# A change to a kernel

A Trainium2 kernel in raw Bass. Each change is traced through the code before it is run; then its result is given, and at the end why.

## The inputs

From the reference program:

~~~python
D_MODEL = 1024
BATCH = 1
SEQ = 2048
DEPTH = 1
D_MIX = D_MODEL
D_MLSTM = D_MIX // 2
D_CONV = D_MIX - D_MLSTM
N_MLSTM_HEADS = 4
HEAD_DIM = D_MLSTM // N_MLSTM_HEADS
CONV_WIDTH = 3
CHUNK = 128
N_EXPERTS = 16
N_GROUPS = 4
EXPERTS_PER_GROUP = N_EXPERTS // N_GROUPS
TOP_K = 2
D_FF_EXPERT = D_MODEL // 2
EXPERT_BLOCK = 128
LN_EPS = 1e-5
ALPHA = (2 * DEPTH) ** 0.25
BETA = (8 * DEPTH) ** -0.25
OFF_Q = 0
OFF_K = OFF_Q + D_MLSTM
OFF_V = OFF_K + D_MLSTM
OFF_O = OFF_V + D_MLSTM
OFF_I = OFF_O + D_MLSTM
OFF_F = OFF_I + N_MLSTM_HEADS
OFF_B = OFF_F + N_MLSTM_HEADS
OFF_C = OFF_B + D_CONV
OFF_X = OFF_C + D_CONV
P_IN = OFF_X + D_CONV
kernel_name = "hybrid_mlstm_shortconv_grouped_moe_deepnorm"
_drawn_inputs = setup_inputs
def setup_inputs(seed: int = 0) -> dict:
    key = jax.random.key(seed)
    ks = jax.random.split(key, 16)
    f32 = jnp.float32
    x = jax.random.normal(ks[0], (BATCH, SEQ, D_MODEL), f32)
    col_scale = jnp.ones((P_IN,), f32).at[OFF_V:OFF_O].set(BETA).at[OFF_X:P_IN].set(BETA)
    w_in = jax.random.normal(ks[1], (DEPTH, D_MODEL, P_IN), f32) * (D_MODEL ** -0.5) * col_scale
    b_in = (0.02 * jax.random.normal(ks[2], (DEPTH, P_IN), f32)).at[:, OFF_F:OFF_B].add(
        jnp.linspace(3.0, 6.0, N_MLSTM_HEADS, dtype=f32))
    conv_w = jax.random.normal(ks[3], (DEPTH, CONV_WIDTH, D_CONV), f32) * (CONV_WIDTH ** -0.5)
    mh_norm_g = 1.0 + 0.02 * jax.random.normal(ks[4], (DEPTH, D_MLSTM), f32)
    w_out = jax.random.normal(ks[5], (DEPTH, D_MIX, D_MODEL), f32) * (D_MIX ** -0.5) * BETA
    ln_mix_g = 1.0 + 0.02 * jax.random.normal(ks[6], (DEPTH, D_MODEL), f32)
    ln_mix_b = 0.02 * jax.random.normal(ks[7], (DEPTH, D_MODEL), f32)
    router_w = jax.random.normal(ks[8], (D_MODEL, N_EXPERTS), f32) * (D_MODEL ** -0.5)
    router_b = 0.01 * jax.random.normal(ks[9], (N_EXPERTS,), f32)
    w_gate = jax.random.normal(ks[10], (DEPTH, N_EXPERTS, D_MODEL, D_FF_EXPERT), f32) * (D_MODEL ** -0.5)
    w_up = jax.random.normal(ks[11], (DEPTH, N_EXPERTS, D_MODEL, D_FF_EXPERT), f32) * (D_MODEL ** -0.5)
    w_down = jax.random.normal(ks[12], (DEPTH, N_EXPERTS, D_FF_EXPERT, D_MODEL), f32) * (D_FF_EXPERT ** -0.5) * BETA
    ln_moe_g = 1.0 + 0.02 * jax.random.normal(ks[13], (DEPTH, D_MODEL), f32)
    ln_moe_b = 0.02 * jax.random.normal(ks[14], (DEPTH, D_MODEL), f32)
    return {"x": x, "w_in": w_in, "b_in": b_in, "conv_w": conv_w, "mh_norm_g": mh_norm_g, "w_out": w_out,
            "ln_mix_g": ln_mix_g, "ln_mix_b": ln_mix_b, "router_w": router_w, "router_b": router_b,
            "w_gate": w_gate, "w_up": w_up, "w_down": w_down, "ln_moe_g": ln_moe_g, "ln_moe_b": ln_moe_b}
def setup_inputs(seed=0):
    import zlib
    import numpy as np
    out = dict(_drawn_inputs(seed))
    spreads = {}
    factors = {'mh_norm_g': 3.752, 'ln_moe_g': 2.744, 'ln_moe_b': 2.873}
    for name, (base, spread) in spreads.items():
        noise = np.random.default_rng([zlib.crc32(name.encode()), seed]).standard_normal(out[name].shape)
        drawn = base * np.exp(spread * noise) if base else spread * noise
        out[name] = __import__('jax').numpy.asarray(drawn.astype(out[name].dtype))
    for name, factor in factors.items():
        out[name] = (out[name] * factor).astype(out[name].dtype)
    return out
~~~

## The kernel

This version passes the check below. Parts that the changes do not touch are left out, as marked.

~~~python
import concourse.bass as bass
from concourse import mybir
from contextlib import ExitStack
P = 128
F32 = mybir.dt.float32
F32R = mybir.dt.float32r
BF16 = mybir.dt.bfloat16
I32 = mybir.dt.int32
ALU = mybir.AluOpType
ACT = mybir.ActivationFunctionType
AX_ = mybir.AxisListType
LN_EPS = 1e-5
BANK = 512
# ... lines 14 to 16 left out
CAP = 288
UT = CAP - 2 * P
COLS = 3
LIST_TILES = (5, 5, 5, 3)
# ... lines 21 to 27 left out
    def sem(name):
        return ctx.enter_context(nc.semaphore(f"{stage}_{name}"))
    return sb, ps, sem
def wait_apart(engine, carrier, sem, value):
    engine.wait_ge(sem, value)
    engine.sem_inc(carrier, 1)
class Kept:
    pass
class Order:
    def __init__(self, engine, sem, per_turn, before=0):
        self.engine, self.sem, self.per_turn, self.before, self.n = engine, sem, per_turn, before, 0
    def step(self, instruction):
        self.n += 1
        instruction.then_inc(self.sem, 1)
    def due(self, turn=0):
        return self.sem, turn * self.per_turn + self.before + self.n
    def wait(self, turn=0):
        self.engine.wait_ge(*self.due(turn))
# ... lines 46 to 48 left out
RT = 4
# ... lines 50 to 59 left out
    v.rows = a[:, 128:128 + 7 * RT].rearrange("p (k n) -> p k n", k=7)
# ... lines 61 to 74 left out
    tiles = S // P
# ... lines 76 to 96 left out
        own.step(pool.affine_select(out=keep.fold[:], in_=keep.fold[:], compare_op=ALU.not_equal, fill=1.0,
                                    base=-TW * k, pattern=[[-1, N_EXPERTS]], channel_multiplier=1))
    own.step(pool.affine_select(out=keep.before, in_=keep.ones, compare_op=ALU.is_gt, fill=0.0, base=0,
                                pattern=[[1, P]], channel_multiplier=-1))
# ... lines 101 to 107 left out
        ins = pe.transpose(v.banks[t % 2][c // 4][:, (c % 4) * P:(c % 4 + 1) * P], rows[:, c * P:(c + 1) * P],
                           keep.ident[:])
# ... lines 110 to 118 left out
        ins = pe.matmul(v.logits[k][strip * TW:(strip + 1) * TW].rearrange("p (t n) -> p t n", t=2),
                        keep.router_w[:, c], v.pairs[k][c], start=(c < STRIPS), stop=(c >= 8 - STRIPS))
# ... lines 121 to 127 left out
        ins = pe.matmul(v.fold[:, t * N_EXPERTS:(t + 1) * N_EXPERTS], v.partial[:, t * P:(t + 1) * P], keep.fold[:],
                        start=True, stop=True)
# ... lines 130 to 142 left out
        ins = pe.matmul(v.counts[:, W:W + E], keep.ones, v.both[:, t * E:(t + 1) * E], start=(t == 0),
                        stop=(t == RT - 1))
# ... lines 145 to 160 left out
    NE, G = N_EXPERTS, N_GROUPS
# ... lines 162 to 236 left out
    own.step(dve.scalar_tensor_tensor(out=w.tile, in0=w.rank, scalar=float(2 * P), in1=w.tile, op0=ALU.is_ge, op1=ALU.add))
# ... lines 238 to 240 left out
    own.step(dve.scalar_tensor_tensor(out=w.place, in0=w.tile, scalar=float(-P), in1=w.rank, op0=ALU.mult, op1=ALU.add))
# ... lines 242 to 247 left out
    for part, by in ((0, w.token), (1, w.high[:].bitcast(F32))):
# ... lines 249 to 255 left out
        ins = pe.matmul(out, w.place_oh[:, k], w.parts[:, k].rearrange("p a b -> p (a b)"), start=(k == 0),
                        stop=(k == 2 * RT - 1))
# ... lines 258 to 271 left out
def mixer(nc, keep, x, w_in, b_in, conv_w, mh_g, w_out, ln_g, ln_b, router_w, router_b, w_gate, w_up, w_down,
          x1_dram, acc_dram, rows_dram, n_groups, alpha):
    S, D = x.shape
    DM = w_out.shape[0] // 2
    NH = 4
    DH = DM // NH
    TAPS = conv_w.shape[0]
    GT = BANK
    NG = S // GT
    NT = GT // P
    KC = D // P
    KH = KC // 2
# ... lines 284 to 292 left out
    NB = 9
    ST = 2 * NB
# ... lines 295 to 318 left out
    ctx = ExitStack()
    with ctx:
        sb, ps, sem = tensors(nc, ctx, "mix")
        xTh, xTl = keep.xT[:, 0], keep.xT[:, 1]
        wh, wl = (sb(n, [P, 2, KH, BANK], F32R) for n in ("w_high", "w_low"))
# ... lines 324 to 326 left out
        wgr = sb("w_gates_raw", [P, KC, 2 * NH])
        GW = KC * NH
        assert GW == 32
        wg = sb("w_gates_split", [P, P + (KC - 1) * NH], F32R)
        gate_run = [wg[:, k * GW:(k + 1) * GW].rearrange("p (c n) -> p c n", c=KC) for k in range(4)]
# ... lines 332 to 335 left out
        CUR = keep.conv_or_residual
        CT = CUR[:, 0:NT * GT].rearrange("p (t n) -> p t n", t=NT)
        U = CUR[:, NT * GT:].rearrange("p (t n) -> p t n", t=NT)
        R = CUR[:, 0:NT * D].rearrange("p (t n) -> p t n", t=NT)
        lnb = keep.ln_bias
        halo = sb("u_halo", [P, NT, 2])
        XN = sb("x_rows", [P, 2, D])
        MB = XN[:].rearrange("p k n -> p (k n)").rearrange("p (h c n) -> p h c n", h=NH, c=NT)
        IG, FF, BR, CM = (sb(n, [NH, GT]) for n in ("row_i", "row_f", "row_b", "row_max"))
# ... lines 345 to 347 left out
        ROWS = sb("rows", [P, GT])
# ... lines 349 to 362 left out
        ident = keep.ident
# ... lines 364 to 372 left out
        acc = [ps(f"acc{t}", [P, BANK]) for t in range(NT)]
        aux = [ps(f"aux{t}", [P, BANK]) for t in range(4)]
# ... lines 375 to 408 left out
        consts_in = sem("consts_in")
        gates_w_in = sem("gates_w_in")
        consts_made = sem("consts_made")
        dve_consts = sem("dve_consts")
        gates_w_split = sem("gates_w_split")
# ... lines 414 to 417 left out
        x_in = [sem(f"x_rows_in{k}") for k in range(2)]
        xt_ps = sem("xT_in_psum")
        xt_h = sem("xT_high_ready")
        xt_done = sem("xT_ready")
# ... lines 422 to 444 left out
        state_done = sem("state_updated")
        y_ps = sem("yT_in_psum")
        yh_done = sem("yT_high_ready")
# ... lines 448 to 454 stand in the diff
        ln_done = sem("ln_normalised")
# ... lines 456 to 462 left out
        N_CONSTS = (6 + TAPS + 2 + 5) * 16
        def w_view(stage):
            b, half = stage // 2, stage % 2
# ... lines 466 to 470 left out
        block = ctx.enter_context(nc.Block())
        @block.sync
# ... lines 473 to 485 stand in the diff
            sp.dma_start(keep.bias_col[:], column(ln_b), allow_slow_non_contiguous=True).then_inc(consts_in, 16)
            for k in range(TAPS):
                sp.dma_start(cw[:, k, :], column(conv_w[k]), allow_slow_non_contiguous=True).then_inc(consts_in, 16)
            sp.dma_start(bi[:], b_in[OFF_I:OFF_F].rearrange("(h a) -> h a", a=1)).then_inc(consts_in, 16)
            sp.dma_start(bf[:], b_in[OFF_F:OFF_B].rearrange("(h a) -> h a", a=1)).then_inc(consts_in, 16)
            for dst, row in ((bv, b_in[2 * DM:3 * DM]), (bo, b_in[3 * DM:4 * DM]), (lng, ln_g), (lnb, ln_b)):
                sp.dma_start(dst[:], row.partition_broadcast(P)).then_inc(consts_in, 16)
            sp.wait_ge(router_zero, 1)
            sp.dma_start(keep.router_w[:, :, 0:N_EXPERTS], router_w.rearrange("(c p) n -> p c n", p=P))\
# ... lines 495 to 501 stand in the diff
                        sp.dma_start(rows_dram[0:NH], IG[:]).then_inc(max_out, 16)
                    if stage == 5:
                        sp.wait_ge(zero_out, 4 * 16)
                        sp.sem_inc(sp_idle, 1)
                        sp.wait_ge(max_out, (g + 1) * 16)
                        sp.dma_start(XN[:].rearrange("p k n -> p (k n)"),
                                     rows_dram[0:NH].rearrange("h n -> (h n)").partition_broadcast(P)).then_inc(max_in, 16)
                        sp.wait_ge(rows_done, g + 1)
                        sp.dma_start(rows_dram[NH:NH + 1, 0:NH * NT].rearrange("a (h c) -> (a h) c", h=NH), SPR[:])\
                          .then_inc(decay_out, 16)
                    if stage == 6:
                        sp.wait_ge(decay_out, (g + 1) * 16)
# ... lines 514 to 520 stand in the diff
            sp.wait_ge(acc_full, (NG - 1) * FULL + OUT0 * NT)
            load_gate_up(sp, keep, w_gate[0], w_up[0])
            sp.wait_ge(s1_ps, NG * NT)
            sp.sem_inc(sp_idle, 1)
            sp.wait_ge(num_ps, NG * NT)
            load_down(sp, keep, w_down[0])
            for t in range(NT):
                sp.wait_ge(v.x1_ready, (NG - 1) * NT + t + 1)
                row = (NG - 1) * GT + t * P
                sp.dma_start(x1_dram[row:row + P], R[:, t]).then_inc(keep.late_x1, 16)
# ... lines 531 to 587 left out
        def _(act):
            own = Order(act, act_own, 0)
            def split_stage(g, stage, after):
                n = g * ST + stage + after * ST
                use = g * NB + stage // 2 + after * NB
                act.wait_ge(raw_in[stage % 2], (use + 1) * 16)
                if stage % 2:
                    act.wait_ge(acc_full, g * FULL + stage // 2 * NT + after * FULL)
                else:
                    act.wait_ge(stage_used, use)
                act.activation(wh[:, stage % 2], raw[:, stage % 2], ACT.Copy).then_inc(split_h, 1)
# ... lines 599 to 614 left out
            def xt_tile(g, t, after):
                act.wait_ge(xt_ps, g * NT + t + 1 + after * NT)
                for k in range(2):
                    ins = act.activation(xTh[:, 4 * k:4 * k + 4, t * P:(t + 1) * P],
                                         aux[2 * (t % 2) + k][:].rearrange("p (c n) -> p c n", c=4), ACT.Copy)
                ins.then_inc(xt_h, 1)
# ... lines 621 to 627 left out
            def extra(g, what, c, routed):
# ... lines 629 to 658 left out
                if what == "X":
# ... lines 660 to 682 stand in the diff
                        own.wait(g)
# ... lines 684 to 755 left out
        def _(dve):
            own = Order(dve, dve_own, 0)
            def split_stage(g, stage, after):
                n = g * ST + stage + after * ST
                dve.wait_ge(split_h, n + 1)
                dve.tensor_tensor(wl[:, stage % 2], raw[:, stage % 2], wh[:, stage % 2].bitcast(F32),
                                  ALU.subtract).then_inc(split_l, 1)
# ... lines 763 to 817 left out
            def xt_tile(g, t, after):
                dve.wait_ge(xt_h, g * NT + t + 1 + after * NT)
                for k in range(2):
                    sl = (slice(None), slice(4 * k, 4 * k + 4), slice(t * P, (t + 1) * P))
                    ins = dve.tensor_tensor(xTl[sl], aux[2 * (t % 2) + k][:].rearrange("p (c n) -> p c n", c=4),
                                            xTh[sl].bitcast(F32), ALU.subtract)
                ins.then_inc(xt_done, 1)
            def extra(g, what, c):
# ... lines 826 to 832 left out
                if what == "Y" or (what == "S1" and c > 0):
# ... lines 834 to 836 left out
                    for h in range(NH):
                        sl = (slice(None), h, slice(cy * P, (cy + 1) * P))
# ... lines 839 to 875 left out
                if what == "S3":
# ... lines 877 to 883 left out
                    ins.then_inc(state_done, 1)
                if what == "X":
                    xt_tile(g, c, 1)
            dve.memset(wg[:].bitcast(F32), 0.0).then_inc(gates_w_split, 1)
# ... lines 888 to 895 left out
            dve.memset(CS[:], 0.0)
# ... lines 897 to 913 stand in the diff
                        extra(g, "Y", NT - 1)
                    if not final or stage + 1 < ST:
                        split_stage(g, (stage + 1) % ST, (stage + 1) // ST)
                    if final and stage + 1 == ST:
                        for t in range(NT):
# ... lines 919 to 922 left out
                            dve.scalar_tensor_tensor(out=R[:, t], in0=R[:, t], scalar=lmv[:, t, 0:1], in1=lng[:],
                                                     op0=ALU.subtract, op1=ALU.mult).then_inc(ln_gained, 1)
# ... lines 925 to 929 left out
                        def add_bias(t):
                            dve.wait_ge(v.turned, g * NT + t + 1)
                            dve.tensor_tensor(R[:, t], R[:, t], lnb[:], ALU.add).then_inc(v.x1_ready, 1)
# ... lines 933 to 939 left out
                        add_bias(3)
# ... lines 941 to 946 stand in the diff
                        own.step(dve.tensor_scalar(CM[:], aux[0][96:96 + NH], bf[:, 0:1], None, ALU.add))
                        own.step(dve.tensor_scalar(FF[:], aux[0][32:32 + NH], 1.0, None, ALU.mult))
                        own.wait(g)
                        dve.tensor_tensor(IG[:], aux[0][0:NH], BR[:], ALU.add)
# ... lines 951 to 971 left out
                    if stage == 2:
                        own.wait(g)
                        last = FF[:].rearrange("h (c n) -> h c n", c=NT)[:, :, P - 1]
# ... lines 975 to 1067 left out
        def _(pe):
# ... lines 1069 to 1072 left out
            def tile(g, stage, t):
                b, half, s = stage // 2, stage % 2, stage % 2
# ... lines 1075 to 1081 left out
                sh, sl = (yTh, yTl) if b >= OUT0 else (xTh, xTl)
                for k in range(KH):
                    kc = half * KH + k
                    first, last = kc == 0, kc == KC - 1
                    cols = slice(t * P, (t + 1) * P)
                    if b in BY_CHANNEL:
                        ins = three(acc[t][:], wh[:, s, k, cols], wl[:, s, k, cols], sh[:, kc], sl[:, kc], first, last)
                    else:
                        ins = three(acc[t][:], sh[:, kc, cols], sl[:, kc, cols], wh[:, s, k], wl[:, s, k], first, last)
                if half:
# ... lines 1092 to 1109 stand in the diff
                    ins = pe.transpose(aux[2 * (t % 2) + k // 4][:, (k % 4) * P:(k % 4 + 1) * P],
                                       rows[:, k * P:(k + 1) * P], ident[:])
                ins.then_inc(xt_ps, 1)
            def extra(g, what, c):
                cols = slice(c * P, (c + 1) * P)
                if what == "S1":
                    if c == 0:
                        pe.wait_ge(nat_done, g + 1)
                    else:
                        pe.wait_ge(num_done, g * NT + c)
                        pe.wait_ge(state_done, g * NT + c)
# ... lines 1121 to 1146 left out
                if what == "Y":
                    pe.wait_ge(y_done, g * NT + c + 1)
                    for h in range(NH):
# ... lines 1150 to 1168 stand in the diff
                        pe.wait_ge(rows_done, g + 1)
                        for c in range(NT):
                            ins = pe.transpose(aux[3][:, c * P:(c + 1) * P], ROWS[:, c * P:(c + 1) * P], ident[:])
# ... lines 1172 to 1174 left out
                    if stage == LAST_Y:
                        pe.wait_ge(yl_done, g * NT + NT - 1)
                    for t in range(NT):
# ... lines 1178 to 1183 stand in the diff
                            pe.wait_ge(keep.oh_done, g)
                            slot_sums(pe, keep, w, aux[0][:, 256:256 + 3 * COLS * N_EXPERTS])
                        if last and (stage, t) == (6, 0):
# ... lines 1187 to 1190 left out
                        if last and (stage, t) == (7, NT - 1):
                            pe.wait_ge(bias_taken, 1)
                            pe.sem_inc(pe_idle, 1)
# ... lines 1194 to 1230 left out
def load_gate_up(engine, keep, w_gate, w_up):
    half = keep.raw_gu.shape[2] // 2
# ... lines 1233 to 1237 left out
def load_down(engine, keep, w_down):
    src = w_down.rearrange("(c p) n -> p c n", p=P)
    half = keep.raw_dn.shape[1] // 2
# ... lines 1241 to 1243 left out
def experts(nc, keep, x1_dram, acc_dram, w_gate, w_up, w_down, ln_g, ln_b, out):
    S, D = out.shape
    NE, _, F = w_gate.shape
    KC = D // P
    FC = F // P
    RING = 3
    NPAIR = keep.pair_rank.shape[1]
    TILES = NPAIR // 2
    NCOL = COLS * NE
    QUARTERS = P // UT
    DQ = D // QUARTERS
    A, B, U = range(COLS)
    AT = (slice(0, P), slice(P, 2 * P), slice(2 * P, CAP))
# ... lines 1257 to 1265 left out
    RTILES = 3
# ... lines 1267 to 1272 left out
    NG = TILES // RT
    SLOT_STEPS = 15
    assert F == BANK and D == 2 * BANK and FC == 4
    ctx = ExitStack()
    with ctx:
        sb, ps, sem = tensors(nc, ctx, "moe")
        raw_gu, raw_dn = keep.raw_gu, keep.raw_dn
        wh, wl = (sb(n, [P, RING, KC, 2, P], F32R) for n in ("gate_up_high", "gate_up_low"))
        dh, dl = (sb(n, [P, FC, D], F32R) for n in ("down_high", "down_low"))
        with nc.sbuf_tensor("moe_slot_one_hots", [P, COLS * D], F32R) as OH:
            pass
        X = sb("x_rows", [P, COLS, D])
        xTh, xTl = (sb(n, [P, KC, CAP], F32R) for n in ("xT_high", "xT_low"))
# ... lines 1286 to 1288 left out
        Y = sb("y_rows", [P, 2, D])
        YU = sb("y_quarter_rows", [P, DQ])
# ... lines 1291 to 1294 left out
        done = keep.router_w[:].rearrange("p c n -> p (c n)")
        last = done[:, 0:2 * NE].rearrange("p (a e) -> p a e", a=2)
# ... lines 1297 to 1302 left out
        same = keep.places
# ... lines 1304 to 1318 left out
        R = [free[:, t * D:(t + 1) * D] for t in range(RTILES)] + [spare[:, COLS + t] for t in range(LIST_TILES[-1])]
# ... lines 1320 to 1324 left out
        py = [ps(f"y_psum{k}", [P, BANK]) for k in range(2)]
        pb = (pg[1], pu[1])
        px = [ps(f"xT_psum{k}", [P, BANK]) for k in range(2)]
# ... lines 1328 to 1331 left out
        gu_h, gu_l, gu_used = sem("gate_up_high_ready"), sem("gate_up_low_ready"), sem("gate_up_used")
# ... lines 1333 to 1336 left out
        x_in = [sem(f"x_rows_in{k}") for k in range(COLS)]
# ... lines 1338 to 1340 left out
        hh_done, hl_done = sem("hiddenT_high_ready"), sem("hiddenT_low_ready")
# ... lines 1342 to 1348 stand in the diff
        end_in = [sem(f"end_rows_in{k}") for k in range(COLS)]
# ... lines 1350 to 1353 left out
        ended, idle, rounds_known = sem("round_ended"), sem("wait_carrier"), sem("rounds_known")
        dve_own, dve_slots = sem("dve_own"), sem("dve_slots_own")
        N_ENGINES = 5
        def trips_wanted(engine, wanted, r):
            wait_apart(engine, idle, rounds_known, r + 1)
# ... lines 1359 to 1394 left out
        def _(pool):
# ... lines 1396 to 1406 left out
            def scatter(r, e, k):
# ... lines 1408 to 1410 left out
                if k == U:
                    wait_apart(pool, idle, yu_done, r * LAST + e + 1)
                    to, rows, index = quarter_rows, YU[:], last_i[:, e:e + 1]
# ... lines 1414 to 1496 left out
            def split_gu(r, n):
                e, f = n // FC, n % FC
                if e == NE:
                    return
                act.wait_ge(gu_in, r * (NE * 64) + (e + 1) * 64)
                if n >= RING:
                    act.wait_ge(gu_used, r * (NE * FC) + n - RING + 1)
                act.activation(wh[:, n % RING].rearrange("p c k n -> p k c n"),
                               raw_gu[:, :, :, f * P:(f + 1) * P], ACT.Copy).then_inc(gu_h, 1)
# ... lines 1506 to 1612 left out
                all_ended(act, r)
        @block.vector
# ... lines 1615 to 1629 stand in the diff
                for v in range(2):
                    dve.wait_ge(dn_h, r * (NE * 2) + 2 * e + v + 1)
                    s = slice(2 * v, 2 * v + 2)
                    dve.tensor_tensor(dl[:, s], raw_dn[:, s], dh[:, s].bitcast(F32), ALU.subtract).then_inc(dn_l, 1)
            def x_low(r, e, k, part):
# ... lines 1635 to 1638 left out
                sl = (slice(None), slice(part * n, (part + 1) * n), AT[k])
                dve.tensor_tensor(xTl[sl], xT_at[k][part][:, 0:n * ROWS[k]].rearrange("p (c n) -> p c n", c=n),
                                  xTh[sl].bitcast(F32), ALU.subtract).then_inc(xl_done, 1)
# ... lines 1642 to 1685 left out
            def rounds_needed(r):
# ... lines 1687 to 1718 left out
                dve.sem_inc(rounds_known, 1)
            def backs(r):
                c = COLS * LAST
                ends = ((A, tok[:, 2, c:c + 1]), (B, tok[:, 2, c + 1:c + 2]), (U, last[:, 0, LAST:]))
                for k, rows in ends:
                    ins = dve.scalar_tensor_tensor(out=back_f[:, k:k + 1], in0=keep.one_round[:], scalar=float(16 * S),
                                                   in1=rows, op0=ALU.mult, op1=ALU.add)
# ... lines 1726 to 1733 stand in the diff
                    own.wait(r)
# ... lines 1735 to 1813 left out
            def row_norm(r, e, first=0, end=RTILES):
# ... lines 1815 to 1819 left out
                for n, i in list(enumerate(BATCH[e]))[first:end]:
                    rows = R[row_tile(i)]
# ... lines 1822 to 1863 left out
            def end_norm(r, n, k):
                if k == U:
                    dve.wait_ge(quarters_in, r * (2 * QUARTERS * 16) + 2 * QUARTERS * 16)
# ... lines 1867 to 1874 left out
            dve.memset(eps[:], LN_EPS).then_inc(eps_made, 1)
# ... lines 1876 to 1895 stand in the diff
                    for part in range(PARTS[k]):
# ... lines 1897 to 1950 left out
        def _(pe):
            def three(out, ah, al, bh, bl, first, last):
                pe.matmul(out, ah, bh, start=first, stop=False)
                pe.matmul(out, ah, bl, start=False, stop=False)
                return pe.matmul(out, al, bh, start=False, stop=last)
            def turn_x(r, e, k):
                if e == NE:
                    return
# ... lines 1959 to 1966 stand in the diff
                    pe.wait_ge(hid_done, r * (NE * FC) + e * FC - 1)
                if k == U:
                    wait_apart(pe, idle, xl_done, r * (NE * X_OPS) + e * X_OPS + 1)
# ... lines 1970 to 1995 left out
            def down(r, e, k):
# ... lines 1997 to 2002 stand in the diff
                        if c % 2 == 0:
                            pe.wait_ge(dn_l, r * (NE * 2) + 2 * e + c // 2 + 1)
                    for q in range(2):
                        s = slice(q * BANK, (q + 1) * BANK)
# ... lines 2007 to 2023 left out
            with pe.Fori(0, wanted) as r:
                with pe.Fori(first, NG) as g:
                    n = r * NG + g
                    wait_apart(pe, idle, keep.s_added, n)
                    wait_apart(pe, idle, keep.oh_done, n + 1)
# ... lines 2029 to 2037 stand in the diff
                    for f in range(FC):
# ... lines 2039 to 2065 left out
def hybrid_layer(nc, x, w_in, b_in, conv_w, mh_g, w_out, ln_mix_g, ln_mix_b, router_w, router_b,
                 w_gate, w_up, w_down, ln_moe_g, ln_moe_b, out, alpha, n_groups):
    S, D = x.shape
    NE = router_w.shape[1]
    x1_dram = nc.dram_tensor("x1", [S, D], F32, kind="Internal").ap()
    acc_dram = nc.dram_tensor("gathered", [S + 4 * P, D], F32, kind="Internal").ap()
    rows_dram = nc.dram_tensor("rows", [8, BANK], F32, kind="Internal").ap()
    ctx = ExitStack()
    with ctx:
        sb, ps, sem = tensors(nc, ctx, "kept")
        keep = Kept()
        keep.ident = sb("identity", [P, P])
        keep.conv_or_residual = sb("conv_or_residual", [P, 4 * (2 * BANK + 2)])
        keep.ln_bias = sb("ln_bias", [P, D])
        keep.most_rounds = -(-S // CAP)
        keep.all_rounds = keep.most_rounds + -(-S // (LIST_TILES[-1] * P))
        tiles = S // P
        keep.pair_rank = sb("pair_rank", [P, 2 * tiles])
        keep.pair_col = sb("pair_column", [P, 2 * tiles])
        keep.pair_gate = sb("pair_gate", [P, 2 * tiles])
        keep.tokp1 = sb("token_plus_1", [P, tiles])
        keep.i128 = sb("iota_slot", [P, P])
        keep.icol = sb("iota_table_column", [P, COLS * NE])
        keep.rank = sb("expert_rank", [P, tiles * NE])
        keep.of_group = sb("of_group", [P, tiles, n_groups])
        keep.last_class = sb("of_last_expert", [P, tiles])
        keep.router_w = sb("router_w", [P, D // P, TW])
        keep.fold = sb("fold_tiles", [P, NE])
        keep.places = sb("places", [P, P])
        keep.before, keep.ones = (keep.places[:, k * P // 2:(k + 1) * P // 2].bitcast(BF16) for k in range(2))
        keep.group_weight, keep.expert_weight = sb("group_weight", [P, n_groups]), sb("expert_weight", [P, NE])
        keep.ecol = sb("expert_column", [P, NE])
        keep.running = sb("tokens_so_far", [P, NE])
        keep.bias_col = sb("ln_bias_column", [P, D // P])
# ... lines 2100 to 2102 left out
        keep.repeat = sb("repeat_rows", [UT, P])
        keep.rounds = sb("rounds", [1, 1], I32)
# ... lines 2105 to 2110 stand in the diff
        keep.qk = sb("queries_keys_or_down_raw", [P, w_down.shape[1] // P, D])
        keep.raw_dn = keep.qk
        keep.gu_in, keep.dn_in = sem("gate_up_raw_in"), sem("down_raw_in")
        keep.late_x1, keep.late_acc = sem("late_x1_stored"), sem("late_alpha_x1_stored")
        keep.x1_ready, keep.turned = sem("x1_ready"), sem("x1T_in_psum")
        keep.taken = [sem(f"x1T_half_taken{k}") for k in range(2)]
        keep.logits_ps, keep.partial_done, keep.logits_done = sem("logits_in_psum"), sem("partial_logits"), sem("folded")
        keep.centred, keep.expd, keep.chosen = sem("logits_centred"), sem("exp_ready"), sem("choices_ready")
        keep.counted, keep.ranked = sem("counts_in_psum"), sem("ranks_ready")
# ... lines 2120 to 2147 left out
~~~

## The check

Each version is built for the chip and then run in the instruction-level simulator with its race detector on. The run must end, and the outputs must be finite and agree with the reference within bounds. A version can fail by a data race, a semaphore race, a deadlock, NaN or inf, wrong values, a read of memory that it has not written, or a refusal by the build. The simulator fills memory that was never written with NaN and refuses most reads of bytes that still belong to an earlier tile. The race detector takes semaphore waits and drains, with what follows from them, as order. Queue order serves between TensorE's matmuls and transposes, except in the row-tile case below; on another engine it does not order a compute instruction's write after an earlier compute instruction's read, whatever the distance. It also counts as data races, when nothing orders them, two engines on one PSUM bank and 32-partition quadrant, reads included; two matmuls from different row tiles of one tiling mode into one bank and quadrant; and two Pool instructions in which different Q7 cores both read or both write the same 16 partitions, the cores being counted from each operand's start partition. A wait on an engine's compute instruction covers its earlier compute instructions. Most reads of SBUF or PSUM bytes last written under another tensor's name are refused, padding included.

## Change 1, to the kernel above

~~~diff
--- before.py
+++ after.py
@@ -448,7 +448,8 @@
         yl_done = sem("yT_low_ready")
         ych_done = sem("y_conv_high_ready")
         conv_done = sem("conv_group_done")
-        first_x = [sem(f"first_rows_in{t}") for t in range(NT)]
+        half_ps, half_h, half_done = sem("first_xT_in_psum"), sem("first_xT_high_ready"), sem("first_xT_ready")
+        first_x, half_x, rest_x = sem("first_tile_in"), sem("first_half_in"), sem("second_half_in")
         res_in = [sem(f"residual_in{t}") for t in range(NT)]
         lvar_done = sem("ln_var_ready")
         ln_gained = sem("ln_gain_applied")
@@ -473,13 +474,19 @@
         def _(sp):
             def load_stage(g, stage, after):
                 n = g * ST + stage + after * ST
-                if after or stage:
+                if after or stage > 1:
                     sp.wait_ge(split_l, n - 1)
                 sp.dma_start(raw[:, stage % 2], w_view(stage)).then_inc(raw_in[stage % 2], 16)
-            for t in range(NT):
-                sp.dma_start(R[:, t], x[t * P:(t + 1) * P]).then_inc(first_x[t], 16)
+            def first_rows(tiles, half, landed):
+                s = slice(KH * P * half, KH * P * (half + 1))
+                rows = x[tiles[0] * P:(tiles[-1] + 1) * P, s].rearrange("(t p) n -> p t n", p=P)
+                sp.dma_start(R[:, tiles[0]:tiles[-1] + 1, s], rows).then_inc(landed, 16)
+            first_rows(range(1), 0, first_x)
+            load_stage(0, 0, 0)
+            first_rows(range(1, NT), 0, half_x)
+            first_rows(range(NT), 1, rest_x)
             sp.dma_start(wgr[:], w_in[:, OFF_I:OFF_B].rearrange("(c p) n -> p c n", p=P)).then_inc(gates_w_in, 16)
-            load_stage(0, 0, 0)
+            load_stage(0, 1, 0)
             for dst, off in ((bq, 0), (bk, DM), (bc_, OFF_C), (bx, OFF_X), (bb, OFF_B)):
                 sp.dma_start(dst[:], column(b_in[off:off + DM]), allow_slow_non_contiguous=True).then_inc(consts_in, 16)
             sp.dma_start(mhg[:], column(mh_g), allow_slow_non_contiguous=True).then_inc(consts_in, 16)
@@ -495,7 +502,7 @@
               .then_inc(router_in, 16)
             sp.dma_start(keep.router_b[0:N_EXPERTS], router_b.rearrange("(e a) -> e a", a=1)).then_inc(router_in, 16)
             def group(g, last):
-                for stage in range(1, ST):
+                for stage in range(2, ST):
                     load_stage(g, stage, 0)
                     if stage == 4:
                         sp.wait_ge(exps_in, g + 1)
@@ -514,7 +521,8 @@
                         sp.dma_start(SPB[:].rearrange("p h c -> p (h c)"),
                                      rows_dram[NH, 0:NH * NT].partition_broadcast(P)).then_inc(decay_in, 16)
                 if not last:
-                    load_stage(g, 0, 1)
+                    for stage in range(2):
+                        load_stage(g, stage, 1)
             with sp.Fori(0, NG - 1) as g:
                 group(g, False)
             group(NG - 1, True)
@@ -660,23 +668,30 @@
                     xt_tile(g, c, 1)
             act.add_instruction(mybir.InstLoadActFuncSet(name=nc.get_next_instruction_name(), ins=[], outs=[],
                                                          act_func_set_id=EXP_AND_LN))
-            for t in range(NT // 2):
-                xt_tile(0, t, 0)
-            act.wait_ge(gates_w_in, 16)
-            act.wait_ge(gates_w_split, 1)
-            act.activation(gate_run[0], wgr[:, :, 0:NH], ACT.Copy)
-            act.activation(gate_run[1], wgr[:, :, NH:], ACT.Copy).then_inc(gates_w_split, 1)
-            for t in range(NT // 2, NT):
-                xt_tile(0, t, 0)
+            def first_xt(t, half, ready, done):
+                act.wait_ge(ready, t + 1)
+                act.activation(xTh[:, KH * half:KH * half + KH, t * P:(t + 1) * P],
+                               (acc, aux)[half][t][:].rearrange("p (c n) -> p c n", c=KH), ACT.Copy).then_inc(done, 1)
+            first_xt(0, 0, half_ps, half_h)
             split_stage(0, 0, 0)
+            for t in range(1, NT):
+                first_xt(t, 0, half_ps, half_h)
+            for t in range(NT):
+                first_xt(t, 1, xt_ps, xt_h)
+                if t == 1:
+                    act.wait_ge(gates_w_in, 16)
+                    act.wait_ge(gates_w_split, 1)
+                    act.activation(gate_run[0], wgr[:, :, 0:NH], ACT.Copy)
+                    act.activation(gate_run[1], wgr[:, :, NH:], ACT.Copy).then_inc(gates_w_split, 1)
             act.wait_ge(dve_consts, 1)
-            act.wait_ge(consts_in, N_CONSTS)
             def group(g, routed, last):
                 for stage in range(ST):
                     if stage == LAST_Y:
                         extra(g, "Y", NT - 1, routed)
                     if not last or stage + 1 < ST:
                         split_stage(g, (stage + 1) % ST, (stage + 1) // ST)
+                    if stage == 0 and not routed:
+                        act.wait_ge(consts_in, N_CONSTS)
                     if stage == 0:
                         act.wait_ge(f_neg, g + 1)
                         own.step(act.activation(CM[:], CM[:], ACT.Exp))
@@ -897,17 +912,23 @@
             dve.memset(ROWS[:], 0.0)
             dve.memset(MS[:], 0.0)
             dve.memset(V[:, :, :, DH:], 1.0).then_inc(dve_consts, 1)
-            for t in range(NT // 2):
-                xt_tile(0, t, 0)
-            dve.wait_ge(gates_w_split, 2)
-            dve.tensor_tensor(gate_run[2], wgr[:, :, 0:NH], gate_run[0].bitcast(F32), ALU.subtract)
-            dve.tensor_tensor(gate_run[3], wgr[:, :, NH:], gate_run[1].bitcast(F32), ALU.subtract)\
-               .then_inc(gates_w_split, 1)
-            for t in range(NT // 2, NT):
-                xt_tile(0, t, 0)
+            def first_xt(t, half, ready, done):
+                dve.wait_ge(ready, t + 1)
+                sl = (slice(None), slice(KH * half, KH * half + KH), slice(t * P, (t + 1) * P))
+                dve.tensor_tensor(xTl[sl], (acc, aux)[half][t][:].rearrange("p (c n) -> p c n", c=KH),
+                                  xTh[sl].bitcast(F32), ALU.subtract).then_inc(done, 1)
+            first_xt(0, 0, half_h, half_done)
             split_stage(0, 0, 0)
+            for t in range(1, NT):
+                first_xt(t, 0, half_h, half_done)
+            for t in range(NT):
+                first_xt(t, 1, xt_h, xt_done)
+                if t == 1:
+                    dve.wait_ge(gates_w_split, 2)
+                    dve.tensor_tensor(gate_run[2], wgr[:, :, 0:NH], gate_run[0].bitcast(F32), ALU.subtract)
+                    dve.tensor_tensor(gate_run[3], wgr[:, :, NH:], gate_run[1].bitcast(F32), ALU.subtract)\
+                       .then_inc(gates_w_split, 1)
             dve.wait_ge(dve_consts, 1)
-            dve.wait_ge(consts_in, N_CONSTS)
             def group(g, routed, final):
                 for stage in range(ST):
                     if stage == LAST_Y:
@@ -941,6 +962,8 @@
                         choices(dve, keep, v_last, own, g, g)
                         ranks(dve, keep, v_last, own, g, g)
                         return
+                    if stage == 0 and not routed:
+                        dve.wait_ge(consts_in, N_CONSTS)
                     if stage == 0:
                         dve.wait_ge(gates_ps, g + 1)
                         own.step(dve.tensor_scalar(BR[:], aux[0][64:64 + NH], bi[:, 0:1], None, ALU.add))
@@ -1092,18 +1115,20 @@
                     ins.then_inc(acc_full, 1)
                 elif t == NT - 1:
                     ins.then_inc(stage_used, 1)
-            def xt_tile(g, t, after):
-                n = g * NT + t + after * NT
-                if after:
-                    rows = XN[:, t % 2]
-                    pe.wait_ge(x_in[t % 2], (g * (NT // 2) + t // 2 + 1) * 16)
-                    if t == 0:
-                        pe.wait_ge(yl_done, g * NT + NT)
-                    elif t == 1:
-                        pe.wait_ge(state_done, g * NT + NT)
-                else:
-                    rows = R[:, t]
-                    pe.wait_ge(first_x[t], 16)
+            def first_xt(t, half, done):
+                pe.wait_ge(rest_x if half else half_x if t else first_x, 16)
+                for k in range(KH):
+                    ins = pe.transpose((acc, aux)[half][t][:, k * P:(k + 1) * P],
+                                       R[:, t, (KH * half + k) * P:(KH * half + k + 1) * P], ident[:])
+                ins.then_inc(done, 1)
+            def xt_tile(g, t):
+                n = g * NT + t + NT
+                rows = XN[:, t % 2]
+                pe.wait_ge(x_in[t % 2], (g * (NT // 2) + t // 2 + 1) * 16)
+                if t == 0:
+                    pe.wait_ge(yl_done, g * NT + NT)
+                elif t == 1:
+                    pe.wait_ge(state_done, g * NT + NT)
                 if t >= 2:
                     pe.wait_ge(xt_done, n - 1)
                 for k in range(KC):
@@ -1150,19 +1175,22 @@
                         ins = pe.transpose(aux[0][:, h * P:(h + 1) * P], NU[:, h, 0:DH], ident[:])
                     ins.then_inc(y_ps, 1)
                 if what == "X":
-                    xt_tile(g, c, 1)
+                    xt_tile(g, c)
             pe.wait_ge(consts_made, 3)
             for t in range(NT):
-                xt_tile(0, t, 0)
+                first_xt(t, 0, half_ps)
             pe.wait_ge(dve_consts, 1)
-            pe.wait_ge(gates_w_split, 3)
-            def group(g, routed, last):
+            pe.wait_ge(half_done, NT)
+            def gates(g):
                 pe.wait_ge(xt_done, g * NT + NT)
                 for k in range(KC):
                     cols = slice(k * NH, k * NH + P)
                     pe.matmul(aux[0][:], wg[:, cols], xTh[:, k], start=(k == 0), stop=False)
                     ins = pe.matmul(aux[0][:], wg[:, cols], xTl[:, k], start=False, stop=(k == KC - 1))
                 ins.then_inc(gates_ps, 1)
+            def group(g, routed, last):
+                if routed:
+                    gates(g)
                 for stage in range(ST):
                     pe.wait_ge(split_l, g * ST + stage + 1)
                     if stage == 5:
@@ -1178,6 +1206,11 @@
                         if stage == LAST_Y and t == NT - 1:
                             pe.wait_ge(yl_done, g * NT + NT)
                         tile(g, stage, t)
+                        if not routed and stage == 0:
+                            first_xt(t, 1, xt_ps)
+                            if t == NT - 1:
+                                pe.wait_ge(gates_w_split, 3)
+                                gates(g)
                         if (stage, t) in SLOT and not (last and stage > LAST_Y):
                             extra(g, *SLOT[(stage, t)])
                         if routed and (stage, t) == (7, 0):
@@ -1342,7 +1375,7 @@
         y_act, y_dve, yu_done = sem("y_first_half"), sem("y_second_half"), sem("y_quarters_ready")
         added = sem("y_added")
         ln_in, quarters_in = sem("ln_in"), sem("ln_quarters_in")
-        same_ps, same_done, eps_made = sem("same_token_in_psum"), sem("same_token_ready"), sem("eps_made")
+        same_done, eps_made = sem("same_token_ready"), sem("eps_made")
         list_oh, list_ps, lists_done = sem("list_one_hots_ready"), sem("lists_in_psum"), sem("lists_ready")
         rows_in, var_done, rs_done = sem("list_rows_in"), sem("row_var_ready"), sem("row_rstd_ready")
         normed, stored = sem("list_rows_normed"), sem("list_rows_stored")
@@ -1615,15 +1648,17 @@
         def _(dve):
             DVE_TURN = 113 + NE * FC
             own = Order(dve, dve_own, DVE_TURN)
+            def low_gu(n):
+                f = n % FC
+                return dve.tensor_tensor(wl[:, n % RING].rearrange("p c k n -> p k c n"),
+                                         raw_gu[:, :, :, f * P:(f + 1) * P],
+                                         wh[:, n % RING].rearrange("p c k n -> p k c n").bitcast(F32), ALU.subtract)
             def split_gu(r, n):
                 e, f = n // FC, n % FC
                 if e == NE:
                     return
                 dve.wait_ge(gu_h, r * (NE * FC) + n + 1)
-                dve.tensor_tensor(wl[:, n % RING].rearrange("p c k n -> p k c n"),
-                                  raw_gu[:, :, :, f * P:(f + 1) * P],
-                                  wh[:, n % RING].rearrange("p c k n -> p k c n").bitcast(F32),
-                                  ALU.subtract).then_inc(gu_l, 1)
+                low_gu(n).then_inc(gu_l, 1)
             def split_dn(r, e):
                 if e == 0:
                     dve.wait_ge(keep.late_acc, RT * 16)
@@ -1726,8 +1761,7 @@
                 own.step(ins)
                 own.wait(r)
                 dve.tensor_copy(back_i[:], back_f)
-                dve.wait_ge(same_ps, r + 1)
-                dve.tensor_scalar(same[:], px[1][:, 0:P], 1.0 / QUARTERS, None, ALU.mult).then_inc(same_done, 1)
+                dve.tensor_scalar(same[:], py[1][:, P:2 * P], 1.0 / QUARTERS, None, ALU.mult).then_inc(same_done, 1)
             def list_one_hots(r, part):
                 def do(instruction):
                     own.step(instruction)
@@ -1876,20 +1910,22 @@
             wanted = one_trip(dve)
             first = dve.alloc_register("first_group")
             dve.reg_mov(first, NG - 1)
-            dve.sem_inc(dve_slots, (NG - 1) * SLOT_STEPS)
-            by_group = Order(dve, dve_slots, SLOT_STEPS)
+            dve.sem_inc(dve_slots, (NG - 1) * (SLOT_STEPS + 1))
+            by_group = Order(dve, dve_slots, SLOT_STEPS + 1)
             with dve.Fori(0, wanted) as r:
                 by_group.n = 0
                 with dve.Fori(first, NG) as g:
                     n = r * NG + g
                     slot_one_hots(dve, keep, w, by_group, n, g)
+                    wait_apart(dve, idle, gu_h, r * (NE * FC) + 1)
+                    by_group.step(low_gu(0))
                     wait_apart(dve, idle, keep.s_ps, n + 1)
                     slots_added(dve, keep, py[0], by_group, n)
                     wait_apart(dve, idle, keep.s_added, n + 1)
-                assert by_group.n == SLOT_STEPS, by_group.n
+                assert by_group.n == SLOT_STEPS + 1, by_group.n
                 dve.reg_mov(first, 0)
+                dve.sem_inc(gu_l, 1)
                 tables(r)
-                split_gu(r, 0)
                 rounds_needed(r)
                 backs(r)
                 for k in range(COLS):
@@ -1959,8 +1995,6 @@
                 wait_apart(pe, idle, x_in[k], r * (NE * 16) + (e + 1) * 16)
                 if k == A and e > 1:
                     pe.wait_ge(yu_done, r * LAST + e - 1)
-                if k == A and e == 0:
-                    pe.wait_ge(same_done, r + 1)
                 if k == A and e == 4:
                     pe.wait_ge(lists_done, r + 1)
                 if k == B and e:
@@ -1997,6 +2031,8 @@
                 if k == A and e:
                     for done in (y_act, y_dve):
                         pe.wait_ge(done, r * (2 * LAST) + 2 * e - 1)
+                elif k == A:
+                    pe.wait_ge(same_done, r + 1)
                 for c in range(FC):
                     if k == A:
                         pe.wait_ge(hl_done, r * (NE * FC) + e * FC + c + 1)
@@ -2029,9 +2065,9 @@
                     slot_sums(pe, keep, w, py[0][:, 0:3 * NCOL])
                 pe.reg_mov(first, 0)
                 pe.wait_ge(last_taken, r + 1)
+                pe.matmul(py[1][:, P:2 * P], keep.repeat[:], keep.repeat[:], start=True, stop=True)
                 pe.matmul(py[1][:, 0:2 * NE], keep.repeat[:], last_in[:].rearrange("p a e -> p (a e)"),
                           start=True, stop=True).then_inc(last_ps, 1)
-                pe.matmul(px[1][:, 0:P], keep.repeat[:], keep.repeat[:], start=True, stop=True).then_inc(same_ps, 1)
                 for k in range(COLS):
                     turn_x(r, 0, k)
                 for e in range(NE):
@@ -2105,6 +2141,7 @@
         keep.slots = sb("slots", [P, 2, COLS * NE])
         keep.oh_done, keep.s_ps, keep.s_added = sem("one_hots_ready"), sem("slots_in_psum"), sem("slots_added")
         keep.thresholds = sb("iota_threshold", [P, 3, keep.most_rounds])
+        ctx.enter_context(nc.sbuf_tensor("kept_pad", [P, 8], F32, side="right"))
         with nc.sbuf_tensor("kept_xT", [P, 2, D // P, BANK], F32R, side="right") as keep.xT:
             pass
         keep.raw_gu = ctx.enter_context(nc.sbuf_tensor("kept_w_gate_up_raw", [P, 2, D // P, BANK], F32, side="right"))
~~~

### Trace

1. Hunks in order.
 - Mixer semaphores: the `first_x` list of four becomes `half_ps/half_h/half_done` and `first_x/half_x/rest_x`.
 - SP: x arrives in three DMAs, and stages 0 and 1 of `raw` are both preloaded. `group` starts at stage 2 and loads two stages for the next group.
 - ACT and DVE: `first_xt` on `acc[t]` (half 0) and `aux[t]` (half 1). The `consts_in` wait moves into group stage 0.
 - PE: `first_xt`, `xt_tile` without `after`, and `gates(g)` moved behind the last stage 0 tile when not routed.
 - Experts: `same_ps` goes. `low_gu(0)` enters the slot loop with `SLOT_STEPS + 1`. The "same" product moves from `px[1]` to `py[1][:, P:2*P]`, and the `same_done` wait moves to `down`.
 - Kept: `kept_pad`, 32 bytes per partition, on the right side.

2. x DMAs. KH = 4, so `s` is 0:512 or 512:1024. `first_rows(range(1), 0)` fills tile 0's first half, `range(1, NT)` tiles 1 to 3's first half, and `range(NT)` half 1 of all four. The source "(t p) n -> p t n" and `R[:, a:b, s]` have the same shape and disjoint pieces. Each semaphore takes one DMA of 16. PE waits `first_x` for (t=0, half 0), `half_x` for t = 1..3 and `rest_x` for half 1. Every read has its own full count of 16.

3. Stage loads. Does any load overwrite `raw` too early?
 - Stages 0 and 1 of group 0 use separate halves, unwaited. Stage 2 waits `split_l >= 1`, meaning stage 0 split. Stage 3 waits 2.
 - With ST = 18, next-group stage 0 is n = 18 and waits 17, so stage 16 is split. Stage 1 is n = 19 and waits 18, so stage 17 is split.
 - A middle group's stage 2, n = 20, waits 19. Last group: nothing extra.
 - `raw_in[1]` reaches (use+1)*16 in order, and the previous load has been split before the next is issued. No two DMAs share a count in flight.

4. Half 0 in `acc`. PE transposes four 128-column blocks into `acc[t]`, 512 fp32, exactly one bank. ACT waits `half_ps >= t+1`, copies to xTh and increments `half_h`. DVE waits `half_h >= t+1`, subtracts and increments `half_done`. PE waits `half_done >= 4` before group 0, so both readers have left every `acc` bank and all of xTh/xTl[0:4] is written. ACT and DVE meet on no bank, since DVE's wait follows ACT's completed instruction.

5. Stage 0 tiles use kc 0..3 only (`half * KH + k`), so the missing second half is not touched. `first = kc == 0` starts `acc[t]` afresh over the transposed data. Stage 1 accumulates kc 4..7 onto it. Between them PE writes only `aux[t]`, different banks, so the written bits of `acc` survive.

6. Half 1. After tile(0,0,t), `first_xt(t, 1, xt_ps)` writes `aux[t]`. ACT waits `xt_ps >= t+1`, DVE waits `xt_h >= t+1`, and `xt_done` ends at 4, as before the change. `gates(0)` waits `xt_done >= 4` before overwriting `aux[0]` and also before stage 1 reads xT[4:8]. Later turns start from n = g*4+t+4, with `xt_done >= n-1` for t >= 2: for t = 2, g = 0 that is 5, unchanged.

7. Can the start lock up?
 - ACT: xt(0,0), split 0 (`raw_in[0]`, `stage_used >= 0`), xt(1..3,0), xt(0,1), xt(1,1), gate copies, xt(2,1), xt(3,1), then `dve_consts` and stage 1 split with `acc_full >= 0`.
 - DVE mirrors it, its `gates_w_split >= 2` coming after xt(1,1).
 - PE needs `split_l >= 1` for tile 0, reachable once ACT and DVE have done xt(0,0). It needs `gates_w_split >= 3` only after the last half 1 transposes are issued.
 - SP issues gate weights and stage 1 without waits. No cycle appears in the printed lines.

8. R shares bytes with CT and U. PE now reads R during stage 0. DVE and ACT enter `group` only after `xt_h`/`xt_ps` reached 4, so their later conv writes follow PE's reads. A Pool user of CUR is in omitted lines; block outputs it could consume would follow these waits.

9. Constants. `consts_in` is waited after the stage 1 split, whose printed body reads only raw and wh, and before DVE reads `bi`, `bf`. With `routed` False for the first group only, later groups inherit it through queue order. The calls are omitted, though routing an earlier group's rows fits g > 0.

10. `low_gu(0)` count. Turn size is 16, the preload is (NG-1)*16, and NG-1 = 3 gives 48. In the first trip r = 0, g = 3 waits are 48 + n, consistent. For r = 1, turn 4 starts at 64, and 48+16 = 64. The assert changes with it. `DVE_TURN` is untouched because `split_gu` never stepped `own`.

11. `gu_l` is raised by a bare `dve.sem_inc`, a sequencer action that per the Trainium skill's PSUM page is not completion of engine work. Does something complete `low_gu` first? `wait_apart(dve, idle, keep.s_added, n + 1)` stands before it, and `slots_added` comes after `low_gu` on the same engine; a wait on its last instruction covers the earlier one. This closes it. In r >= 1 the four repeated writes of `wl[:,0]` are separated by the same wait, and PE sees one increment, after all of them. PE's readers from the previous round ended before the round did.

12. `gu_h >= r*64+1` now precedes `slots_added`. A cycle would need ACT's first split to depend on DVE's slots; `split_gu` itself waits only `gu_in`, whose first load SP issued in the mixer. Its place in ACT's program is omitted. ACT's OH or table work ahead of it is not visible.

13. "same" in `py[1]`. Columns 128:256 come first, then 0:32 with `start=True`. The skill's PSUM page says the start clears bits, not data, so the first result survives. The `last_ps` increment on the second matmul covers the first. DVE has no printed `last_ps` wait before `backs`, but `backs` reads `last`, derived from that product, with no other wait, so `tables` or `rounds_needed` must already have ordered it. `down` for e = 0, A waits `same_done` before writing `py`. `px[1]` has no product left to protect. A reader of `same` before the first `down` is not printed, and lists come around e = 4.

14. Space grows by 32 bytes on the right side; the xT and raw_gu alias moves together. The total cannot be formed. The mixer's semaphore count rises by two.

15. Weighing: no fault follows from the printed lines. The riskiest access is DVE's read of `py[1][:, P:2*P]` without its own wait, closed by `last_ps` behind the product in PE order and by the reads of `last`. Next is the bare `gu_l` increment, closed by the `s_added` wait. A pass is forecast, with residual doubt on ACT's order in the experts.

Verdict before the run: it passes the check (chance of passing: 80 in 100).

### Result

The version passed the check. It also gave the right result on a Trainium2 chip.

## Why change 1 passed

A near version failed with a semaphore race:

~~~text
SemaphoreRace: PE (I-3365) waits for semaphore $179 mix_first_rows_in0 >= 16, which can be met by SP (I-53) (incremented it to 16) and also by SP (I-57) (incremented it to 32): on hardware the wait may pass after either.
~~~

From that version to this one (the hunks that bear on the fault; 12 others are left out):

~~~diff
--- before.py
+++ after.py
@@ -450,5 +450,5 @@
         conv_done = sem("conv_group_done")
         half_ps, half_h, half_done = sem("first_xT_in_psum"), sem("first_xT_high_ready"), sem("first_xT_ready")
-        first_x = [sem(f"first_rows_in{t}") for t in range(NT)]
+        first_x, half_x, rest_x = sem("first_tile_in"), sem("first_half_in"), sem("second_half_in")
         res_in = [sem(f"residual_in{t}") for t in range(NT)]
         lvar_done = sem("ln_var_ready")
@@ -478,11 +478,14 @@
                     sp.wait_ge(split_l, n - 1)
                 sp.dma_start(raw[:, stage % 2], w_view(stage)).then_inc(raw_in[stage % 2], 16)
+            def first_rows(tiles, half, landed):
+                s = slice(KH * P * half, KH * P * (half + 1))
+                rows = x[tiles[0] * P:(tiles[-1] + 1) * P, s].rearrange("(t p) n -> p t n", p=P)
+                sp.dma_start(R[:, tiles[0]:tiles[-1] + 1, s], rows).then_inc(landed, 16)
+            first_rows(range(1), 0, first_x)
             load_stage(0, 0, 0)
-            for t in range(NT):
-                sp.dma_start(R[:, t, 0:KH * P], x[t * P:(t + 1) * P, 0:KH * P]).then_inc(first_x[t], 16)
-            for t in range(NT):
-                sp.dma_start(R[:, t, KH * P:], x[t * P:(t + 1) * P, KH * P:]).then_inc(first_x[t], 16)
+            first_rows(range(1, NT), 0, half_x)
+            first_rows(range(NT), 1, rest_x)
+            sp.dma_start(wgr[:], w_in[:, OFF_I:OFF_B].rearrange("(c p) n -> p c n", p=P)).then_inc(gates_w_in, 16)
             load_stage(0, 1, 0)
-            sp.dma_start(wgr[:], w_in[:, OFF_I:OFF_B].rearrange("(c p) n -> p c n", p=P)).then_inc(gates_w_in, 16)
             for dst, off in ((bq, 0), (bk, DM), (bc_, OFF_C), (bx, OFF_X), (bb, OFF_B)):
                 sp.dma_start(dst[:], column(b_in[off:off + DM]), allow_slow_non_contiguous=True).then_inc(consts_in, 16)
@@ -1110,5 +1117,5 @@
                     ins.then_inc(stage_used, 1)
             def first_xt(t, half, done):
-                pe.wait_ge(first_x[t], 16 * (half + 1))
+                pe.wait_ge(rest_x if half else half_x if t else first_x, 16)
                 for k in range(KH):
                     ins = pe.transpose((acc, aux)[half][t][:, k * P:(k + 1) * P],
~~~

The change splits the first load of x by column half, so tile 0 is written by two DMAs. The order must say which half has landed before PE transposes it. Each of the three DMAs in `first_rows` raises its own semaphore once, by 16: `first_x`, `half_x` or `rest_x`. PE picks the matching one in `pe.wait_ge(rest_x if half else half_x if t else first_x, 16)`.

The near version sent both halves of tile t to `first_x[t]` and waited `pe.wait_ge(first_x[t], 16 * (half + 1))`, with no wait on SP between the DMAs. The message names that case: PE I-3365 waits `mix_first_rows_in0 >= 16`, which I-53 or I-57 can meet. By issue order these are likely the two column halves of tile 0.

The deciding rule is in the message and in the Trainium skill's DMA page. The writes of DMAs in flight together are not ordered, and increments from a later one can fill the count of an earlier one, so a wait for one of them alone needs a semaphore that the others do not raise. On a chip the near version could have transposed rows not yet landed (not run).

Twelve other hunks between the two versions are not shown; the message names only this semaphore.

The trace in hindsight. The forecast was right. Step 2 decided it: three DMAs, three semaphores, each a single count of 16 under every PE read. Recounted: stage loads wait 1, 2, 17 and 18; `xt_done >= 5` for t = 2, g = 0; the slot preload is 3 * 16 = 48; six mixer semaphores replace four.

Step 13 rested partly on omitted lines: it inferred the `last_ps` wait before `backs`, and whether anything reads `same` before the first `down` could not be seen in the printed lines. Step 11 relied on the omitted body of `slots_added` and on the unseen end of a round, step 12 on ACT's omitted program, step 8 on a Pool user not shown, step 9 on omitted `group` calls. The pass settles these doubts for the checker on the paths and rounds that ran, and the chip gave the right result.

To carry over. When one load is split into several DMAs that are in flight together, check that each wait for a part reads a semaphore that no other of those DMAs raises. A lower threshold on a shared count does not identify the part that landed.
